# A change to a kernel

A Trainium2 kernel in raw Bass. Each change is traced through the code before it is run; then its result is given, and at the end why.

## The inputs

From the reference program:

~~~python
D_MODEL = 1024
BATCH = 1
SEQ = 128
DEPTH = 2
DEC_BATCH = 1
DEC_SEQ = 512
PAST_LEN = 128
GRID_W = 64
HEAD_DIM = 64
N_GROUPS = 4
GROUP_WIDTH = D_MODEL // N_GROUPS
N_HEADS = GROUP_WIDTH // HEAD_DIM
D_FF = ((8 * D_MODEL // 3 + 255) // 256) * 256
N_MOD = 9
GLA_RANK = 16
GLA_TAU = 16.0
CHUNK = 64
Q_BLOCK = 128
NA_KH = 8
NA_KW = 16
NA_QC = 16
NA_KCB = NA_QC + NA_KW
ROPE_BASE = 10000.0
EPS = 1e-6
SPLIT_SIZES = (GROUP_WIDTH,) * 4 + (2 * GLA_RANK,) + (GROUP_WIDTH,) * 3 + (GROUP_WIDTH,) * 4 + (2 * N_HEADS, 2 * N_HEADS) + (GROUP_WIDTH,) * 4
N_IN = sum(SPLIT_SIZES)
SPLIT_POINTS = tuple(int(s) for s in np.cumsum(SPLIT_SIZES)[:-1])
kernel_name = 'hybrid_diffusion_step'
~~~

The reference program's inputs, by name, type and shape:

~~~text
x_prompt: float32 [1, 128, 1024]
x_sample: float32 [1, 512, 1024]
cache_na_k: float32 [1, 2, 4, 128, 64]
cache_na_v: float32 [1, 2, 4, 128, 64]
state_gla: float32 [1, 2, 2, 4, 64, 64]
state_mlstm_C: float32 [1, 2, 2, 4, 64, 64]
state_mlstm_n: float32 [1, 2, 2, 4, 64]
state_mlstm_m: float32 [1, 2, 2, 4]
state_ret: float32 [1, 2, 2, 4, 64, 64]
c: float32 [1, 1024]
c_ctx: float32 [1024]
w_mod: float32 [2, 1024, 9216]
b_mod: float32 [2, 9216]
norm_w: float32 [2, 6, 1024]
ffn_w1: float32 [2, 2, 1024, 2816]
ffn_w3: float32 [2, 2, 1024, 2816]
ffn_w2: float32 [2, 2, 2816, 1024]
w_in: float32 [2, 1024, 3888]
w_out: float32 [2, 1024, 1024]
gla_w_a2: float32 [2, 2, 16, 256]
gla_b_a: float32 [2, 2, 256]
gla_norm_w: float32 [2, 64]
na_rpb: float32 [2, 4, 15, 31]
mlstm_b_i: float32 [2, 2, 4]
mlstm_b_f: float32 [2, 2, 4]
ret_decay: float32 [2, 2, 4]
ret_norm_w: float32 [2, 64]
~~~

## The kernel

This version passes the check below. Parts that the changes do not touch are left out, as marked.

~~~python
import concourse.bass as bass
from concourse import mybir
from contextlib import ExitStack
FP = mybir.dt.float32
FR = mybir.dt.float32r
ALU = mybir.AluOpType
ACT = mybir.ActivationFunctionType
AXX = mybir.AxisListType.X
P = 128
DM = 1024
KT = DM // P
SEQ, DEC = 128, 512
NTOK = SEQ + DEC
NT = NTOK // P
# ... lines 15 to 18 left out
HD = 64
NH = 4
# ... lines 21 to 31 left out
MOD_U = 3 * KT // 2
# ... lines 33 to 62 left out
def build(nc, I, O):
    ctx = ExitStack()
    with ctx:
# ... lines 66 to 68 left out
        def sem(name):
            s = ctx.enter_context(nc.semaphore(name))
            sems.append(s)
            return s
        xT = sb("xT", KT * NTOK)[:, :].rearrange("p (k n) -> p k n", k=KT)
# ... lines 74 to 76 left out
        modS = sb("modS", 9 * KT * 2)[:, :].rearrange("p (m c) -> p m c", c=2)
        gs_all = sb("gs", 3 * KT * 2)[:, :].rearrange("p (s m c) -> p s m c", s=3, c=2)
        gg_all = sb("gg", 3 * KT * 2)[:, :].rearrange("p (s m c) -> p s m c", s=3, c=2)
        cond = sb("cond", KT * 2)[:, :].rearrange("p (m c) -> p m c", c=2)
        rstd = sb("rstd", NTOK)
# ... lines 82 to 84 left out
        h2 = split_sb("h2", KT * NTOK)[:, :, :].rearrange("p s (k n) -> p s k n", k=KT)
        w_split = [split_sb(f"wsplit{i}", SLOT_W) for i in range(SLOTS)]
        ARENA_W = 20736
# ... lines 88 to 92 left out
        def C(name, parts=P):
            a, w = CONSTS[name]
            return const[0:parts, a:a + w]
        def W(name, parts=P):
            a, w = PARAMS[name]
            return par[0:parts, a:a + w]
# ... lines 99 to 102 left out
        sqb = area(2 * GF_T * NTOK, NTOK)
        mrow = area(2 * GF_T * NTOK + NTOK, 256)
        yT = tiles(area(ARENA_W - KT * NTOK, KT * NTOK), KT)
# ... lines 106 to 115 left out
        GX = rstd[:, :]
        GY = area(T0 + 4264, NTOK)
        GM = area(T0 + 4904, NTOK)
        GF = area(T0 + 5544, NTOK)
        GK = area(T0 + 6184, NTOK)
# ... lines 121 to 140 left out
        Dm = area(T0 + 3624, 1024).rearrange("p (z a f i) -> p z a f i", z=2, a=2, f=2)
        qdec = area(T0 + 4648, 512).rearrange("p (z f i) -> p z f i", z=2, f=2)
        qk2 = nc.alloc_sbuf_tensor_at("na_qk", [P, 2, 4 * NTOK], FR, offset=arena_at + 4 * 1280)[:, :, :]\
# ... lines 144 to 148 left out
        SB = [area(T0 + NTOK * i, NTOK) for i in (0, 1)]
        PT = area(T0 + 1280, NTOK)
        rpb = area(T0 + 1920, NH * 14 * HD)
        ident, ones = C("ident"), C("ones")
        causal = C("causal").rearrange("p (z i) -> p z i", z=2)
# ... lines 154 to 164 left out
        mtr_done = sem("mtr_done")
# ... lines 166 to 172 left out
        h_hi = sem("h_hi")
        cat_hi = sem("cat_hi")
        cat_split = sem("cat_split")
        init_loaded = sem("init_loaded")
        st_out = sem("st_out")
        na_out = sem("na_out")
        m_out = sem("m_out")
        unit_done = sem("unit_done")
# ... lines 181 to 186 stand in the diff
        hmul_ready = sem("hmul_ready")
        h_ready = sem("h_ready")
        silu_done = sem("silu_done")
        x_ready = sem("x_ready")
        gate_pre = sem("gate_pre")
        gate_sp = sem("gate_sp")
# ... lines 193 to 201 left out
        akt_done = sem("akt_done")
        akt_ready = sem("akt_ready")
        lg_ready = sem("lg_ready")
        lg_sp = sem("lg_sp")
        dec_ready = sem("dec_ready")
# ... lines 207 to 212 stand in the diff
        s_ready = sem("s_ready")
        p_done = sem("p_done")
        wl_done = sem("wl_done")
        w_ready = sem("w_ready")
        a_done = sem("a_done")
# ... lines 218 to 241 left out
        G_C, G_A, G_D = 0, 1, 2
# ... lines 243 to 255 left out
        with nc.Block() as block:
# ... lines 257 to 261 left out
            def _(act):
                act.dma_start(xT, I["x"]).then_inc(x_loaded, 16)
# ... lines 264 to 266 left out
        with nc.Fori(0, DEPTH) as l:
            with nc.Block() as block:
                @block.sync
                def _(sp):
# ... lines 271 to 277 left out
                    with sp.Fori(0, MOD_U // 2) as i:
                        for u in range(2):
                            load(u, SLOT_W, I["w_mod"][l, i * 2 + u], i)
                    for s, j in ((0, 0), (2, 1)):
                        for grp in range(2):
                            n = U_FFN[s] + grp * GRP_U[s]
                            f0 = j * FT + grp * GF_T
                            if s == 0:
                                m0 = MOD_U * (1 + grp)
                                load(n, SLOT_W, I["w_mod"][l, m0])
                                load(n + 1, SLOT_W, I["w13"][l, f0])
                                load(n + 2, SLOT_W, I["w_mod"][l, m0 + 1])
                                with sp.Fori(0, GF_T - 1) as i:
                                    load(n + 3, SLOT_W, I["w13"][l, i + (f0 + 1)], i, ds=1)
                                    load(n + 4, SLOT_W, I["w_mod"][l, i + (m0 + 2)], i)
                                n += GF_T + MOD_U
# ... lines 294 to 312 left out
                def _(pool):
                    def split(n, words, i=0, du=2):
# ... lines 315 to 320 left out
                        nc.gpsimd.tensor_scalar(w[:, 0], src, 1.0, 1.0, ALU.mult, ALU.mult).then_inc(pool_hi, 1)
# ... lines 322 to 345 left out
                def _(pe):
# ... lines 347 to 371 left out
                    def sums(v, n=None):
# ... lines 373 to 386 left out
                        if v:
                            pe.wait_ge(rstd_ready, v + 1)
# ... lines 389 to 401 left out
                    def first_products(s, base, blocks):
                        for k in range(KT):
                            pe.wait_ge(h_ready, KT * s + k + 1)
# ... lines 405 to 414 left out
                    def up(n, i=0, du=2, between=None):
# ... lines 416 to 420 left out
                        feature_major(base + 2 * BANK, value, h2).then_inc(unit_done, 1)
# ... lines 422 to 425 left out
                    def ffn(s, j):
                        for grp in range(2):
# ... lines 428 to 439 left out
                            if s == 0:
# ... lines 441 to 446 left out
                                n += GF_T + MOD_U
# ... lines 448 to 462 left out
                    def features(n, need=None, part=None):
                        base = claim(n)
                        w = split_ap(n, KT * 256).rearrange("p s (k m c) -> p s k m c", k=KT, m=2)
                        for m in range(2):
                            last = feature_major(base + 2 * m * BANK, w[:, :, :, m], h2, need=None if m else need)
# ... lines 468 to 470 left out
                    def tokens(n):
                        base = claim(n)
                        w = split_ap(n, KT * 256).rearrange("p s (k c) -> p s k c", k=KT)
                        for t in range(NT):
                            for k in range(KT):
                                last = three_pass(ps[:, base + t * GW:base + (t + 1) * GW],
                                                  [h2[:, p, k, t * P:(t + 1) * P] for p in range(2)],
# ... lines 478 to 485 left out
                    def scan_group(g, z, k2, q2, qi, kt, v, vw):
# ... lines 487 to 494 left out
                        def scores(t):
# ... lines 496 to 498 left out
                            if g == G_C:
                                for f, a in HEADS:
                                    row = z * 32 + 2 * f + a
                                    c = b + a * BANK + GW + f * P
                                    mm(ps[:, c:c + P], ident[:, row:row + 1].to_broadcast([P, P]),
                                       GY[:, t * P:(t + 1) * P], start=True, stop=True)
                            for f, a in HEADS:
                                rows = slice(a * HD, (a + 1) * HD)
                                c = b + a * BANK + f * P
                                last = mm(ps[:, c:c + P], k2[rows, f, t * P:(t + 1) * P],
                                          q2[rows, f, t * P:(t + 1) * P], start=True, stop=True)
                            last.then_inc(p_done, 1)
                        def output(t):
# ... lines 512 to 517 stand in the diff
                            own = t == 0 or g == G_C
                            for h, (f, a) in enumerate(HEADS):
                                last = mm(ps[:, o + h * vw:o + (h + 1) * vw], Asb[t % 2][:, a, f, :],
                                          v[:, t, h * vw:(h + 1) * vw], start=h == 0, stop=own,
                                          skip_group_check=True)
                            if t:
# ... lines 524 to 530 left out
                        if (g, z) == (G_C, 0):
                            pe.wait_ge(kt_ready, 2)
# ... lines 533 to 548 left out
                    for a, b in ((0, 3), (3, MOD_U // 2 - 1)):
# ... lines 550 to 556 left out
                    mod_turn(MOD_U - 1, MOD_U - 1)
# ... lines 558 to 568 left out
                    for t in range(NT):
                        for a, rows in enumerate((GX, GF, GM, GK)):
# ... lines 571 to 575 left out
                    for z in range(2):
                        for f in range(2):
                            c = 7 * BANK + (z * 2 + f) * NT
                            for a in range(2):
                                row = z * 32 + 2 * f + a
                                last = mm(ps[a * HD:(a + 1) * HD, c:c + NT],
                                          ident[0:64, row:row + 1].to_broadcast([64, HD]),
                                          small[0:64, 16:16 + NT], start=True, stop=True)
                    last.then_inc(gate_t, 1)
                    for z in range(2):
                        pe.wait_ge(kt_ready, z + 1)
# ... lines 587 to 621 left out
                    for t in range(NT):
                        if t >= 2:
                            pe.wait_ge(rt_evac, t - 1)
# ... lines 625 to 627 left out
                    pe.wait_ge(rt_evac, NT)
                    for z in range(2):
                        pe.wait_ge(kt_ready, 2 + z + 1)
                        if z:
                            pe.wait_ge(ot_done, R(G_D, 0, NT - 1))
                        scan_group(G_D, z, FM[:, 2:4, :], FM[:, 0:2, :], QD, tiles(ktD, NT), tiles(Vd, NT), HD)
                    pe.wait_ge(ot_done, R(G_D, 1, NT - 1))
# ... lines 635 to 640 left out
                    def na_scores(b):
# ... lines 642 to 645 left out
                        rows = slice(a * HD, (a + 1) * HD)
# ... lines 647 to 652 left out
                        else:
                            keys(c, [qk2[rows, p, 2 + f, P:NTOK] for p in range(2)])
# ... lines 655 to 696 left out
                def _(act):
# ... lines 698 to 701 left out
                    def norm(v, n0, per):
                        for k in range(KT):
                            if v % 2 == 0:
                                if v:
                                    act.wait_ge(x_ready, KT * (v // 2 - 1) + k + 1)
                                last = fn(yT[:, k, :], xT[:, k, :], ACT.Square)
                            else:
# ... lines 709 to 711 left out
                                    act.wait_ge(unit_evac, EV(n0 + k // per))
                                if k:
                                    act.wait_ge(acc_add, KT * (v // 2 + 1) + k)
                                last = fn(sqb, yT[:, k, :], ACT.Square)
                            last.then_inc(sq_ready, 1)
# ... lines 717 to 723 stand in the diff
                                last.then_inc(y_scaled, 1)
                        ln_exp()
                        act.wait_ge(ss_done, v + 1)
                        fn(halves(rstd[:, :]), acc(2 * BANK), ACT.Ln, scale=1.0 / DM, bias=eps)
                        act.drain()
                        fn(rstd[:, :], rstd[:, :], ACT.Exp, scale=-0.5).then_inc(rstd_ready, 1)
                    def modulate(s):
                        for k in range(KT):
                            act.wait_ge(hmul_ready, KT * s + k + 1)
                            for c, cols in enumerate((slice(0, SEQ), slice(SEQ, NTOK))):
                                last = fn(h2[:, 0, k, cols], yT[:, k, cols], ACT.Identity,
                                          bias=modS[:, 3 * KT * s + k, c:c + 1])
                            last.then_inc(h_hi, 1)
                    def ffn(s, j):
                        def one(n, i2, f, count, per):
                            act.wait_ge(a_lo, i2 * per + (count + 1))
                            act.wait_ge(unit_done, i2 * 2 + UD(n))
                            fn(halves(rstd[:, :]), acc(half(n)), ACT.Silu).then_inc(silu_done, 1)
                            act.wait_ge(unit_evac, i2 * 2 + EV(n))
                            fn(f, rstd[:, :], ACT.Copy).then_inc(a_hi, 1)
# ... lines 744 to 747 left out
                        for grp in range(2):
# ... lines 749 to 751 left out
                            if s == 0:
                                with act.Fori(0, GF_T) as i:
                                    one(n + 1, i, hi[:, bass.ds(i * NTOK, NTOK)], c, 1)
                            else:
                                with act.Fori(0, GF_T // 2) as i:
                                    for u in range(2):
                                        one(n + u, i, hi[:, bass.ds(i * (2 * NTOK) + u * NTOK, NTOK)], c + u, 2)
# ... lines 759 to 764 left out
                    def softplus(buf, n):
                        act.drain()
                        fn(buf, buf, ACT.Exp, scale=-1.0)
                        act.drain()
                        return fn(buf, buf, ACT.Ln, bias=1.0)
                    def head_rstd(c):
# ... lines 771 to 773 left out
                        act.drain()
# ... lines 775 to 778 left out
                    def cat_upper(k):
                        if k % 2 == 0:
                            act.wait_ge(cat_done, k // 2 + 1)
                        fn(h2[:, 0, k, :], catP[k // 2][:, k % 2, :], ACT.Copy).then_inc(cat_hi, 1)
# ... lines 783 to 863 left out
                    for z in range(2):
                        for h, (f, a) in enumerate(HEADS):
                            fn(Dm[:, z, a, f, :], diff[:, z, :], ACT.Exp, scale=lg[:, 4 * z + h:4 * z + h + 1])
# ... lines 867 to 870 left out
                    for t in range(NT):
                        act.wait_ge(rt_done, t + 1)
                        b = (t % 2) * BANK
                        fn(FM[:, :, t * P:(t + 1) * P], tiles(ps[:, b:b + BANK], 4), ACT.Copy).then_inc(rt_evac, 1)
                    for z in range(2):
                        state_in(G_D, z)
                        state_out(G_D, z)
# ... lines 878 to 886 left out
                    def probs(b):
                        n = P if b < NH else NTOK
# ... lines 889 to 891 left out
                    def turned(b):
                        n = P if b < NH else NTOK
# ... lines 894 to 918 left out
                def _(dve):
# ... lines 920 to 927 left out
                    normw = tiles(W("normw"), 6)
                    def mod_rows(n, i2):
                        dve.wait_ge(unit_done, i2 * 2 + UD(n))
                        V.tensor_copy(mrow[0:2, :], ps[0:2, half(n):half(n) + 256]).then_inc(mrow_ready, 1)
                    def mod_cols(n, q, i1=0):
                        dve.wait_ge(mtr_done, i1 + (q + 1))
                        m = i1 * 2 + 2 * q
# ... lines 935 to 946 stand in the diff
                        sq = sqb if v else yT[:, k, :]
                        if k == 0:
                            last = V.tensor_copy(rstd[:, :], sq)
                        else:
# ... lines 951 to 975 stand in the diff
                            if k < KT:
                                dve.wait_ge(y_scaled, KT * s + k + 1)
                                V.tensor_tensor(yT[:, k, :], yT[:, k, :], rstd[:, :], ALU.mult).then_inc(y_norm, 1)
                            if k:
                                dve.wait_ge(y_norm, KT * s + k)
                                V.tensor_tensor(xT[:, k - 1, :], xT[:, k - 1, :], yT[:, k - 1, :], ALU.add)\
                                    .then_inc(x_ready, 1)
                    def ffn(s, j):
                        lo, hi = (a2[:, p].rearrange("p k n -> p (k n)") for p in (1, 0))
                        def one(n, i2, at, count, per):
                            dve.wait_ge(silu_done, i2 * per + (count + 1))
                            V.tensor_tensor(halves(rstd[:, :]), halves(rstd[:, :]), acc(half(n) + 2 * BANK), ALU.mult)\
                                .then_inc(unit_evac, 1)
                            dve.wait_ge(a_hi, i2 * per + (count + 1))
                            V.tensor_tensor(lo[:, at], rstd[:, :], hi[:, at].bitcast(FP), ALU.subtract)\
                                .then_inc(a_lo, 1)
                        def down(n, i2, dst, grp):
# ... lines 993 to 996 left out
                            else:
                                last = V.tensor_tensor(dst, dst, acc(half(n)), ALU.add)
                            last.then_inc(unit_evac, 1)
                        y0 = ARENA_W - KT * NTOK
                        for grp in range(2):
                            n = U_FFN[s] + grp * GRP_U[s]
                            c = j * FT + grp * GF_T
                            q = MOD_U * (1 + grp)
                            if s == 0:
                                mod_rows(n, 0)
                                with dve.Fori(0, GF_T) as i:
                                    mod_cols(n, q, i)
                                    one(n + 1, i, bass.ds(i * NTOK, NTOK), c, 1)
                                    mod_rows(n + 2, i)
                                mod_cols(n + 2 * GF_T, q + GF_T)
                                n += GF_T + MOD_U
                            else:
                                with dve.Fori(0, GF_T // 2) as i:
                                    for u in range(2):
                                        one(n + u, i, bass.ds(i * (2 * NTOK) + u * NTOK, NTOK), c + u, 2)
                                one(n + GF_T - 1, 0, slice((GF_T - 1) * NTOK, GF_T * NTOK), c + GF_T - 1, 0)
                                n += GF_T
                            for u in range(2):
                                down(n + u, 0, yT[:, u, :], grp)
                            if grp:
                                add_square(2 * s + 1, 0)
                            with dve.Fori(0, KT // 2 - 1) as i:
                                for u in range(2):
                                    down(n + 2 + u, i, arena[:, bass.ds(i * (2 * NTOK) + (y0 + (2 + u) * NTOK), NTOK)],
# ... lines 1026 to 1029 left out
                    def evac_features(n, dst, scale=None):
# ... lines 1031 to 1035 left out
                        else:
                            last = V.tensor_scalar(dst, src, scale, None, ALU.mult)
                        last.then_inc(unit_evac, 1)
                    def evac_tokens(n, dst, scale=1.0):
# ... lines 1040 to 1045 left out
                        V.tensor_scalar(dst, src, scale, None, ALU.mult).then_inc(unit_evac, 1)
                    def scan_group(g, z, bmask, decay):
                        def attention(t):
# ... lines 1049 to 1071 left out
                            V.tensor_tensor(Asb[t % 2], pr, m, ALU.mult).then_inc(a_done, 1)
                        def output(t):
                            dve.wait_ge(o_done, R(g, z, t))
                            o = (6 + t % 2) * BANK
                            if g == G_C:
# ... lines 1077 to 1079 left out
                                else:
                                    inter = tiles(ps[:, (t % 2) * BANK:(t % 2) * BANK + 2 * SW], NH)
                                    V.tensor_tensor(CT[:, t], inter,
                                                    GT[:, t, 1, z * 32:z * 32 + NH].unsqueeze(2)
                                                    .to_broadcast([P, NH, HD + 1]), ALU.mult)
                                    dve.drain()
                                    V.tensor_tensor(CT[:, t], CT[:, t], out, ALU.add).then_inc(ot_done, 1)
                            elif z == 0:
                                V.tensor_copy(OT[:, t, :], ps[:, o:o + GW]).then_inc(ot_done, 1)
                            else:
                                V.tensor_tensor(OT[:, t, :], OT[:, t, :], ps[:, o:o + GW], ALU.add)\
# ... lines 1091 to 1094 left out
                        for t in range(NT):
                            dve.wait_ge(u_done, R(g, z, t))
                            u = tiles(ps[:, (t % 2) * BANK:(t % 2) * BANK + 2 * w], 2)
                            if g == G_A:
                                for f in range(2):
                                    last = V.scalar_tensor_tensor(Tst[:, t, f, 0:w], u[:, f, :],
                                                                  small[:, 106 + f * NT + t:107 + f * NT + t],
                                                                  bmask, ALU.mult, ALU.mult)
                            else:
                                last = V.tensor_tensor(Tst[:, t, :, 0:w], u,
                                                       bmask.unsqueeze(1).to_broadcast([P, 2, w]), ALU.mult)
# ... lines 1106 to 1109 left out
                        for a, b in zip(o[:-1], o[1:]):
                            dve.drain()
                            if a == o[0]:
                                dve.wait_ge(init_loaded, 16 * Z(g, z))
                            for f in range(2):
                                last = V.scalar_tensor_tensor(Sin[:, b, f, 0:w], Sin[:, a, f, 0:w], decay(f, a),
                                                              Tst[:, a, f, 0:w], ALU.mult, ALU.add)
                        if g == G_A:
                            dve.drain()
                            for f in range(2):
                                last = V.tensor_tensor(Tst[:, 1:NT, f, 0:w], Sin[:, 1:NT, f, 0:w],
                                                       small[:, 117 + f * NT:121 + f * NT].unsqueeze(2)
                                                       .to_broadcast([P, NT - 1, w]), ALU.mult)
# ... lines 1123 to 1129 left out
                    def cat_lower(k):
                        dve.wait_ge(cat_hi, k + 1)
                        V.tensor_tensor(h2[:, 1, k, :], catP[k // 2][:, k % 2, :], h2[:, 0, k, :].bitcast(FP),
                                        ALU.subtract).then_inc(cat_split, 1)
                    def head_norm(c, w, gate, centred):
                        heads = [P, NT * NH, HD]
                        sq = Tq
                        dve.drain()
                        if centred:
                            V.reduce_sum(small[:, 64:84], OTh, axis=AXX)
                            dve.drain()
                            V.tensor_scalar(small[:, 64:84], small[:, 64:84], 1.0 / HD, None, ALU.mult)
                            dve.drain()
                            V.tensor_tensor(OTh, OTh, small[:, 64:84].unsqueeze(2).to_broadcast(heads), ALU.subtract)
                            dve.drain()
                        dve.wait_ge(st_out, 16 * 2 * (c + 1))
                        V.tensor_tensor(sq, OTh, OTh, ALU.mult)
                        dve.drain()
                        V.reduce_sum(small[:, 64:84], sq, axis=AXX).then_inc(nrm_in, 1)
                        dve.wait_ge(nrm_out, c)
                        V.tensor_tensor(OTh, OTh, small[:, 64:84].unsqueeze(2).to_broadcast(heads), ALU.mult)
                        dve.drain()
                        V.tensor_tensor(OTh, OTh, w.unsqueeze(1).to_broadcast(heads), ALU.mult)
                        dve.drain()
                        dve.wait_ge(act_gate, c + 1)
                        V.tensor_tensor(OTh, OTh, gate.rearrange("p (a e) -> p a e", e=HD), ALU.mult)\
# ... lines 1156 to 1162 stand in the diff
                                mod_rows(2 * a + 1 + u, i)
# ... lines 1164 to 1179 stand in the diff
                    b0 = half(U_GATES)
                    gb = W("gb")
                    V.memset(GY[64:128, :], 0.0)
                    V.memset(GM[0:64, :], 0.0)
                    V.memset(GF[0:64, :], 0.0)
                    V.tensor_scalar(halves(GX[0:96, :]), acc(b0)[0:96], gb[0:96, 0:1], None, ALU.add)
                    V.tensor_scalar(halves(GY[0:64, :]), acc(b0 + 2 * BANK)[0:64], gb[0:64, 1:2], None, ALU.add)\
                        .then_inc(unit_evac, 1)
                    dve.drain()
# ... lines 1189 to 1196 left out
                    dve.drain()
                    V.tensor_tensor(GY[0:64, :], GY[0:64, :], GK[0:64, :], ALU.subtract)
                    dve.drain()
                    m0 = W("m0")
                    carry = C("carry")
                    for z, rows in enumerate((slice(0, NH), slice(32, 32 + NH))):
                        for cols, init in (((0, SEQ), 0.0), ((SEQ, NTOK), m0[rows, :])):
                            s = slice(*cols) if z == 0 else slice(cols[1] - 1, cols[0] - 1 if cols[0] else None, -1)
                            V.tensor_tensor_scan(out=GM[rows, s], data0=GY[rows, s], data1=GX[rows, s], initial=init,
                                                 op0=ALU.add, op1=ALU.max)
                        s = slice(None) if z == 0 else slice(None, None, -1)
                        V.tensor_tensor_scan(out=GF[rows, s], data0=carry[rows, :], data1=GY[rows, s], initial=0.0,
                                             op0=ALU.mult, op1=ALU.add)
                    dve.drain()
                    mlast, mprev, rlast, wprev = (small[0:64, a:a + NT] for a in (0, 5, 10, 16))
                    r0, r1 = slice(0, NH), slice(32, 32 + NH)
                    V.tensor_copy(mlast[r0], GM[r0, P - 1::P])
                    V.tensor_copy(small[32:36, 0:NT], GM[r1, 0::P])
                    V.tensor_copy(small[r0, 6:7], m0[r0])
                    V.tensor_copy(small[r1, 9:10], m0[r1])
                    V.tensor_copy(small[r0, 7:10], GM[r0, 2 * P - 1:4 * P:P])
                    V.tensor_copy(small[r1, 6:9], GM[r1, 2 * P:4 * P + 1:P])
                    V.tensor_tensor(GY[0:64, :], GF[0:64, :], GM[0:64, :], ALU.subtract)
                    V.tensor_tensor(GX[0:64, :], GX[0:64, :], GF[0:64, :], ALU.subtract)
                    dve.drain()
                    V.tensor_copy(rlast[r0], GY[r0, P - 1::P])
                    V.tensor_copy(small[32:36, 10:10 + NT], GY[r1, 0::P])
                    dve.drain()
                    V.tensor_tensor(tiles(GF[0:64, :], NT), tiles(GY[0:64, :], NT),
                                    mprev.unsqueeze(2).to_broadcast([64, NT, P]), ALU.add)
                    V.tensor_tensor(tiles(GK[0:64, :], NT), tiles(GX[0:64, :], NT),
                                    rlast.unsqueeze(2).to_broadcast([64, NT, P]), ALU.add)
                    V.tensor_tensor(wprev, rlast, mprev, ALU.add).then_inc(gate_log, 1)
                    dve.wait_ge(gate_cols, 1)
                    keys = ps[:, 4 * BANK:4 * BANK + 1280].rearrange("p (t h e) -> p t h e", t=NT, h=NH)
                    for z in range(2):
                        V.tensor_tensor(ktC[z].rearrange("p (t h e) -> p t h e", t=NT, h=NH), keys,
                                        GT[:, :, 3, z * 32:z * 32 + NH].unsqueeze(3).to_broadcast([P, NT, NH, HD]),
                                        ALU.mult).then_inc(kt_ready, 1)
                    for z in range(2):
                        scan_group(G_C, z, C("blockn"),
                                   lambda f, t: small[:, 24 + (2 * z + f) * NT + t:25 + (2 * z + f) * NT + t])
                        dve.drain()
# ... lines 1240 to 1242 left out
                        V.scalar_tensor_tensor(dt, den, -1.0, den, ALU.mult, ALU.max)
                        dve.drain()
                        V.tensor_tensor(dt, dt, GT[:, :, 2, z * 32:z * 32 + NH], ALU.max)
                        dve.drain()
                        V.reciprocal(d, d)
                        dve.drain()
                        num, inv = CT[:, :, :, 0:HD], dt.unsqueeze(3).to_broadcast([P, NT, NH, HD])
                        o4 = OT.rearrange("p t (h e) -> p t h e", h=NH)
                        if z == 0:
                            V.tensor_tensor(o4, num, inv, ALU.mult)
                        else:
                            V.tensor_tensor(num, num, inv, ALU.mult)
                            dve.drain()
                            V.tensor_tensor(o4, o4, num, ALU.add)
                        dve.drain()
                    dve.wait_ge(act_gate, 1)
                    V.tensor_tensor(OT, OT, tiles(Oc, NT), ALU.mult).then_inc(fin_ready, 1)
# ... lines 1260 to 1262 left out
                    for z in range(2):
                        dve.wait_ge(asp_done, z + 1)
                        V.scalar_tensor_tensor(Wk, QM.rearrange("p f n -> p (f n)"), 0.0, Wk, ALU.min, ALU.subtract)
                        dve.drain()
                        s = slice(None) if z == 0 else slice(None, None, -1)
                        for f in range(2):
                            V.tensor_tensor_scan(out=tiles(Bk, 2)[:, f, s], data0=carry, data1=tiles(Wk, 2)[:, f, s],
                                                 initial=0.0, op0=ALU.mult, op1=ALU.add)
                        dve.drain()
                        b3 = tiles(Bk, 2 * NT)
                        mid, end = (b3[:, :, 63], b3[:, :, P - 1]) if z == 0 else (b3[:, :, 64], b3[:, :, 0])
                        V.tensor_tensor(tiles(Wk, 2 * NT), b3, mid.unsqueeze(2).to_broadcast([P, 2 * NT, P]),
                                        ALU.subtract)
                        V.tensor_copy(small[:, 96:106], end)
                        V.tensor_tensor(small[:, 106:116], end, mid, ALU.subtract)
                        V.tensor_copy(small[:, 116:126], mid).then_inc(ad_ready, 1)
                        dve.wait_ge(ae_ready, z + 1)
                        V.tensor_tensor(QM, QM, FM[:, 0:2, :], ALU.mult)
                        V.tensor_tensor(KM, KM, FM[:, 2:4, :], ALU.mult).then_inc(aqk_ready, 1)
# ... lines 1282 to 1285 left out
                    dve.drain()
                    rope = C("rope").rearrange("p (t s e) -> p t s e", t=NT, s=2)
                    for t in range(NT):
                        x8 = tiles(RQK[:, t, :], 2 * NH)
                        V.tensor_tensor(tiles(rot1[:, t, :], 2 * NH), x8,
                                        rope[:, t, 0, :].unsqueeze(1).to_broadcast([P, 2 * NH, HD]), ALU.mult)
# ... lines 1292 to 1294 left out
                        for b in range(2):
                            V.tensor_tensor(r5[:, :, :, b, :], x5[:, :, :, 1 - b, :],
                                            s5[:, :, b, :].unsqueeze(1).to_broadcast([P, 2 * NH, 2, 16]), ALU.mult)
                    dve.drain()
                    V.tensor_tensor(RQK, rot1, rot2, ALU.add).then_inc(rot_ready, 1)
# ... lines 1300 to 1302 left out
                    dve.drain()
                    V.tensor_tensor(lg, lg, small[:, 144:156], ALU.subtract)
                    dve.drain()
                    pc = C("poscol")
                    for z in range(2):
                        last = V.tensor_scalar(small[:, 160 + 4 * z:164 + 4 * z], lg[:, 4 * z:4 * z + 4],
                                               pc[:, z:z + 1], None, ALU.mult)
                    last.then_inc(lg_ready, 1)
# ... lines 1311 to 1330 stand in the diff
                    V.tensor_copy(kc2[:, 0], kc)
                    def evac_split(n, f, scale):
                        dve.wait_ge(unit_done, UD(n))
                        src = ps[:, half(n):half(n) + 4 * BANK].rearrange("p (a n) -> p a n", a=4)[:, :, 0:HALF]
                        hi, lo = (qk2[:, p, f:f + 2, :].rearrange("p k n -> p (k n)")
                                  .rearrange("p (a n) -> p a n", a=4) for p in range(2))
                        V.tensor_scalar(hi, src, scale, None, ALU.mult)
                        if f:
                            V.tensor_copy(knew, src[:, 0::2, 0:P])
                        dve.drain()
                        V.scalar_tensor_tensor(lo, src, scale, hi.bitcast(FP), ALU.mult, ALU.subtract)\
                            .then_inc(unit_evac, 1)
                    evac_split(U_B, 0, QSCALE)
                    V.tensor_tensor(kc2[:, 1], kc, kc2[:, 0].bitcast(FP), ALU.subtract)
                    dve.wait_ge(rpb_loaded, 16)
                    r3 = rpb.rearrange("p (m c) -> p m c", c=HD)
                    V.tensor_tensor(r3, r3, C("namask").unsqueeze(1).to_broadcast([P, 14 * NH, HD]), ALU.add)
                    evac_split(U_B + 1, 2, 1.0)
                    evac_tokens(U_B + 2, tiles(Vn, NT))
                    dve.drain()
                    def na_in(b):
# ... lines 1352 to 1360 left out
                        else:
                            m = (h * 14 + 6 - 2 * (t - 1)) * HD
                            V.tensor_tensor(s[:, 0:DEC], ps[:, c:c + DEC], rpb[:, m:m + DEC], ALU.add)
                            V.tensor_copy(s[:, DEC:NTOK], ps[:, c + BANK:c + BANK + P]).then_inc(na_read, 1)
                            n = NTOK
                        dve.drain()
                        V.tensor_reduce(out=small[:, 176 + b:177 + b], in_=s[:, 0:n], op=ALU.max, axis=AXX,
                                        negate=True).then_inc(na_max, 1)
                    def na_outp(b):
# ... lines 1370 to 1372 left out
                        dve.drain()
                        o = (6 + b % 2) * BANK
                        last = V.tensor_scalar(OT[:, t, h * HD:(h + 1) * HD], ps[:, o:o + HD],
                                               small[:, 220 + b:221 + b], None, ALU.mult)
# ... lines 1377 to 1385 left out
                    dve.drain()
# ... lines 1387 to 1389 left out
                    for q in range(4):
                        if q < 3:
                            evac_features(U_OUT + q, yT[:, 2 * q:2 * q + 2, :])
                        else:
                            b = half(U_OUT + q)
                            dve.wait_ge(out_part, 1)
                            V.tensor_copy(halves(yT[:, 2 * q, :]), acc(b)).then_inc(out_evac, 1)
# ... lines 1397 to 1399 left out
                    V.tensor_copy(halves(yT[:, KT - 1, :]), acc(b + 2 * BANK)).then_inc(unit_evac, 1)
# ... lines 1401 to 1403 left out
                    norm_in(2)
# ... lines 1405 to 1410 left out
        with nc.Block() as block:
            @block.sync
            def _(sp):
                sp.dma_start(O["y"], xT).then_inc(y_out, 16)
                sp.wait_ge(y_out, 16)
def constants():
# ... lines 1417 to 1435 left out
    causal = np.stack([i[None] >= j, i[None] <= j], 1)
# ... lines 1437 to 1445 left out
def lay_out(v):
# ... lines 1447 to 1496 left out
    for h in range(NH):
        fa, a = h // 2, h % 2
        rows, cols = slice(a * HD, (a + 1) * HD), slice(a * HD, (a + 1) * HD)
# ... lines 1500 to 1517 left out
    I = {k: nc.dram_tensor("in_" + k, a.shape, FP, kind="ExternalInput").ap() for k, a in arrays.items()}
# ... lines 1519 to 1533 left out
~~~

## The check

Each version is built for the chip and then run in the instruction-level simulator with its race detector on. The run must end, and the outputs must be finite and agree with the reference within bounds. A version can fail by a data race, a semaphore race, a deadlock, NaN or inf, wrong values, a read of memory that it has not written, or a refusal by the build. The simulator fills memory that was never written with NaN and refuses most reads of bytes that still belong to an earlier tile.

## Change 1, to the kernel above

~~~diff
--- before.py
+++ after.py
@@ -181,6 +181,7 @@
         unit_evac = sem("unit_evac")
         par_loaded = sem("par_loaded")
         mod_ready = sem("mod_ready")
+        gate_ready = sem("gate_ready")
         sq_ready = sem("sq_ready")
         ss_done = sem("ss_done")
         rstd_ready = sem("rstd_ready")
@@ -207,6 +208,7 @@
         rot_ready = sem("rot_ready")
         rt_done = sem("rt_done")
         rt_evac = sem("rt_evac")
+        qd_ready = sem("qd_ready")
         kt_ready = sem("kt_ready")
         u_done = sem("u_done")
         t_done = sem("t_done")
@@ -512,6 +514,8 @@
                             pe.wait_ge(a_done, R(g, z, t))
                             if t == 1:
                                 pe.wait_ge(s_ready, Z(g, z))
+                                if g == G_D:
+                                    pe.wait_ge(qd_ready, z + 1)
                             if t >= 2:
                                 pe.wait_ge(ot_done, R(g, z, t - 2))
                             o = (6 + t % 2) * BANK
@@ -717,7 +721,7 @@
                             if v % 2:
                                 act.drain()
                                 if k == 0:
-                                    act.wait_ge(mod_ready, v // 2 + 1)
+                                    act.wait_ge(gate_ready, v // 2 + 1)
                                 for c, cols in enumerate((slice(0, SEQ), slice(SEQ, NTOK))):
                                     last = fn(yT[:, k, cols], yT[:, k, cols], ACT.Copy,
                                               scale=gg_all[:, v // 2, k, c:c + 1])
@@ -935,12 +939,15 @@
                         V.tensor_tensor(modS[:, bass.ds(m, 2), :], tiles(ps[:, half(n) + BANK:half(n) + BANK + 4], 2),
                                         par[:, bass.ds(m + PARAMS["bmod"][0], 2)]
                                         .unsqueeze(2).to_broadcast([P, 2, 2]), ALU.add).then_inc(unit_evac, 1)
+                    def mod_gates(s):
+                        m0 = 3 * KT * s
+                        g = normw[:, 2 * s + 1, :].unsqueeze(2).to_broadcast([P, KT, 2])
+                        V.scalar_tensor_tensor(gg_all[:, s], modS[:, m0 + 2 * KT:m0 + 3 * KT, :],
+                                               1.0 if s == 1 else 0.5, g, ALU.mult, ALU.mult).then_inc(gate_ready, 1)
                     def mod_scales(s):
                         m0 = 3 * KT * s
-                        g = lambda i: normw[:, i, :].unsqueeze(2).to_broadcast([P, KT, 2])
-                        V.scalar_tensor_tensor(gg_all[:, s], modS[:, m0 + 2 * KT:m0 + 3 * KT, :],
-                                               1.0 if s == 1 else 0.5, g(2 * s + 1), ALU.mult, ALU.mult)
-                        V.scalar_tensor_tensor(gs_all[:, s], modS[:, m0 + KT:m0 + 2 * KT, :], 1.0, g(2 * s),
+                        g = normw[:, 2 * s, :].unsqueeze(2).to_broadcast([P, KT, 2])
+                        V.scalar_tensor_tensor(gs_all[:, s], modS[:, m0 + KT:m0 + 2 * KT, :], 1.0, g,
                                                ALU.add, ALU.mult).then_inc(mod_ready, 1)
                     def add_square(v, k, i=0):
                         dve.wait_ge(sq_ready, i * 2 + (KT * v + k + 1))
@@ -951,25 +958,26 @@
                             dve.wait_ge(acc_add, i * 2 + (KT * ((v + 1) // 2) + k))
                             last = V.tensor_tensor(rstd[:, :], rstd[:, :], sq, ALU.add)
                         last.then_inc(acc_add, 1)
+                    def norm_step(s, k):
+                        parts = tuple(enumerate((slice(0, SEQ), slice(SEQ, NTOK))))
+                        if k < KT:
+                            for c, cols in parts:
+                                last = V.scalar_tensor_tensor(yT[:, k, cols], xT[:, k, cols], gs_all[:, s, k, c:c + 1],
+                                                              rstd[:, cols], ALU.mult, ALU.mult)
+                            last.then_inc(hmul_ready, 1)
+                        if k:
+                            m = k - 1
+                            dve.wait_ge(h_hi, KT * s + m + 1)
+                            for c, cols in parts:
+                                last = V.scalar_tensor_tensor(h2[:, 1, m, cols], yT[:, m, cols],
+                                                              modS[:, 3 * KT * s + m, c:c + 1],
+                                                              h2[:, 0, m, cols].bitcast(FP), ALU.add, ALU.subtract)
+                            last.then_inc(h_ready, 1)
                     def norm_in(s):
                         dve.wait_ge(mod_ready, s + 1)
                         dve.wait_ge(rstd_ready, 2 * s + 1)
-                        parts = tuple(enumerate((slice(0, SEQ), slice(SEQ, NTOK))))
                         for k in range(KT + 1):
-                            if k < KT:
-                                for c, cols in parts:
-                                    last = V.scalar_tensor_tensor(yT[:, k, cols], xT[:, k, cols],
-                                                                  gs_all[:, s, k, c:c + 1], rstd[:, cols],
-                                                                  ALU.mult, ALU.mult)
-                                last.then_inc(hmul_ready, 1)
-                            if k:
-                                m = k - 1
-                                dve.wait_ge(h_hi, KT * s + m + 1)
-                                for c, cols in parts:
-                                    last = V.scalar_tensor_tensor(h2[:, 1, m, cols], yT[:, m, cols],
-                                                                  modS[:, 3 * KT * s + m, c:c + 1],
-                                                                  h2[:, 0, m, cols].bitcast(FP), ALU.add, ALU.subtract)
-                                last.then_inc(h_ready, 1)
+                            norm_step(s, k)
                     def norm_out(s):
                         dve.wait_ge(rstd_ready, 2 * s + 2)
                         for k in range(KT + 1):
@@ -1156,7 +1164,7 @@
                             .then_inc(fin_ready, 1)
                     Tq = area(T0, 1280).rearrange("p (a e) -> p a e", e=HD)
                     mod_rows(0, 0)
-                    for a, b in ((0, 1), (1, 2), (2, MOD_U // 2 - 1)):
+                    for a, b in ((0, 1), (1, 2), (2, 3)):
                         with dve.Fori(0, b - a) as i:
                             for u in range(2):
                                 mod_cols(2 * a + u, 2 * a + u, i * 2)
@@ -1164,16 +1172,27 @@
                         if a < 2:
                             for k in range(a * KT // 2, (a + 1) * KT // 2):
                                 add_square(0, k)
-                    mod_cols(MOD_U - 2, MOD_U - 2)
-                    mod_rows(MOD_U - 1, 0)
-                    mod_cols(MOD_U - 1, MOD_U - 1)
+                    for n in range(6, 8):
+                        mod_cols(n, n)
+                        mod_rows(n + 1, 0)
                     dve.drain()
                     mod_scales(0)
-                    norm_in(0)
+                    dve.wait_ge(mod_ready, 1)
+                    dve.wait_ge(rstd_ready, 1)
+                    for n in range(8, MOD_U):
+                        for k in (2 * n - 16, 2 * n - 15):
+                            norm_step(0, k)
+                        mod_cols(n, n)
+                        if n + 1 < MOD_U:
+                            mod_rows(n + 1, 0)
+                    norm_step(0, KT)
+                    mod_gates(0)
                     ffn(0, 0)
                     dve.drain()
                     mod_scales(1)
                     mod_scales(2)
+                    mod_gates(1)
+                    mod_gates(2)
                     norm_out(0)
                     norm_in(1)
                     dve.wait_ge(unit_done, UD(U_GATES))
@@ -1311,20 +1330,21 @@
                     evac_tokens(U_D + 2, tiles(Vd, NT))
                     evac_tokens(U_D + 3, tiles(Gd, NT))
                     dve.wait_ge(dec_ready, 1)
-                    dm = Dm.rearrange("p z a f i -> p z (a f) i")
-                    V.tensor_tensor(dm, dm, causal.unsqueeze(2).to_broadcast([P, 2, 4, P]), ALU.mult)
-                    dve.wait_ge(rt_evac, NT)
                     for z in range(2):
                         if z:
                             dve.wait_ge(o_done, R(G_D, 0, NT - 1))
                         V.tensor_tensor(ktD.rearrange("p (t h e) -> p t h e", t=NT, h=NH),
                                         RQK[:, :, GW:2 * GW].rearrange("p t (h e) -> p t h e", h=NH),
                                         small[:, 160 + 4 * z:164 + 4 * z].unsqueeze(1).unsqueeze(3)
-                                        .to_broadcast([P, NT, NH, HD]), ALU.mult)
+                                        .to_broadcast([P, NT, NH, HD]), ALU.mult).then_inc(kt_ready, 1)
+                        if z == 0:
+                            dm = Dm.rearrange("p z a f i -> p z (a f) i")
+                            V.tensor_tensor(dm, dm, causal.unsqueeze(2).to_broadcast([P, 2, 4, P]), ALU.mult)
+                            dve.wait_ge(rt_evac, NT)
                         V.tensor_tensor(QD.rearrange("p f (t i) -> p f t i", t=NT),
                                         FM[:, 0:2, :].rearrange("p f (t i) -> p f t i", t=NT),
                                         qdec[:, z].unsqueeze(2).to_broadcast([P, 2, NT, P]), ALU.mult)\
-                            .then_inc(kt_ready, 1)
+                            .then_inc(qd_ready, 1)
                         scan_group(G_D, z, C("block"), lambda f, t: small[:, 168 + 2 * z + f:169 + 2 * z + f])
                     head_norm(2, W("rnw"), Gd, True)
                     kc = tiles(W("kc"), 2)
~~~

### Trace

1. Hunks, in order.
- Semaphores `gate_ready` and `qd_ready` are added.
- PE `output(t)`: at `t == 1`, `g == G_D`, a new wait `qd_ready >= z + 1`.
- ACT `norm`: the wait before reading `gg_all` moves from `mod_ready` to `gate_ready`.
- DVE: `mod_scales` keeps the `gs_all` write; new `mod_gates` writes `gg_all[:, s]` from `modS` and increments `gate_ready`.
- `norm_in` body moves into `norm_step(s, k)` with the same text.
- Opening loop: third range `(2, 5)` becomes `(2, 3)`.
- Units 6 to 11 are unrolled, `norm_step(0, k)` interleaved with units 8 to 11; `mod_gates(0)` follows `norm_step(0, KT)`; `mod_gates(1)`, `(2)` follow `mod_scales(2)`.
- G_D: `kt_ready` moves to the `ktD` write, the `QD` write increments `qd_ready`, the `Dm` mask and the `rt_evac` wait move into `z == 0`.

2. Constants. `KT = 8`, `MOD_U = 12`, `NT = 5`. `mod_cols(n, q)` writes `modS[:, 2q:2q+2]`. For `s = 0`: columns 0 to 7 shift, 8 to 15 scale, 16 to 23 gate.

3. Unit sequence on DVE. `mod_rows(0)`; loops a = 0, 1, 2 with one trip each: cols 0, rows 1, ..., cols 5, rows 6. Then n = 6: cols 6, rows 7; n = 7: cols 7, rows 8; n = 8 to 10: cols n, rows n+1; n = 11: cols 11. The order of `mrow_ready` and `unit_evac` increments equals the old one. For unit 7 the old call was `mod_rows(5 + u, i=1)`, waiting `i2 * 2 + UD(5)`; the new one waits `UD(7)`. `UD` and `half` are left out; the stride of two units per trip matches two counts per trip for these single-increment units.

4. `mod_scales(0)` reads `modS[:, 8:16]`, written by units 4 to 7. `dve.drain()` stands between `mod_cols(7, 7)` and it. `gs_all[:, 0]` is then covered by `dve.wait_ge(mod_ready, 1)`. `norm_step` reads `modS[:, m]`, m = 0 to 7, units 0 to 3, also before that drain. ACT `modulate` reads the same columns after `hmul_ready`, which follows the drain.

5. Interleave. n = 8: k = 0, 1; n = 9: 2, 3; n = 10: 4, 5; n = 11: 6, 7; then `norm_step(0, 8)`. All nine steps occur once: `hmul_ready` reaches 8, `h_ready` reaches 8.

6. Can the early `dve.wait_ge(rstd_ready, 1)` deadlock? It now comes before `mod_cols(8, 8)`. `rstd_ready` needs ACT's `wait_ge(ss_done, 1)`, so PE must issue `sums(0)` without needing the evacuation of unit 8. PE keeps `for a, b in ((0, 3), (3, MOD_U // 2 - 1))`, a split after three trips; the place of `sums(0)` lies in lines 550 to 556, which are left out. A split at 3 lies before unit 8. The `h_hi` waits depend on ACT `modulate(0)`, which waits only on `hmul_ready`. `mrow` and `yT` are disjoint areas by their offsets as far as printed. No cycle is shown by the printed lines.

7. Who wrote what `mod_gates(0)` reads, and what orders it? It reads `modS[:, 16:24]`, written by units 8 to 11. The last write is `mod_cols(11, 11)`, `modS[:, 22:24]`, which increments `unit_evac`. The DVE stream after it:
- `mod_rows` is skipped since `n + 1 < MOD_U` is false for n = 11;
- `norm_step(0, 8)`: `dve.wait_ge(h_hi, 8)`, two `scalar_tensor_tensor`, `h_ready`;
- `mod_gates(0)` reads `modS[:, 16:24]`.
There is no `dve.drain()` and no wait on `unit_evac` between. In the old code the line `dve.drain()` after `mod_cols(MOD_U - 1, MOD_U - 1)` ordered this read; that drain now stands after unit 7.

8. Does `h_hi >= 8` carry the order through ACT? `h_hi` count 8 comes from `modulate(0)` at k = 7, after `act.wait_ge(hmul_ready, 8)`. Count 8 of `hmul_ready` is raised by `norm_step(0, 7)`, issued before `mod_cols(11, 11)`. So that wait covers DVE work up to k = 7 only, which includes `mod_cols` 8, 9 and 10 at most, and not unit 11. The only other wait nearby, `mtr_done >= 12`, precedes the write itself. The Trainium skill, "VectorE: DVE Perf Modes", states that the per-op pipeline flush does not make a same-engine read-after-write safe and that the vendor's compiler treats it as needing a semaphore; it also notes that one intervening op removed the stale read in measurement. Two ops intervene here, so the values may come out right, but no semaphore or drain orders the write of `modS[:, 22:24]` with its read. This unordered pair exists on every schedule, in layer 0.

9. `mod_gates(1)`, `(2)` read `modS[:, 40:48]` and `[:, 64:72]`, written inside `ffn(0, 0)`; the `dve.drain()` after `ffn(0, 0)` closes these. ACT waits `gate_ready >= 1, 2, 3` for v = 1, 3, 5; three increments per layer, all from DVE in that order. Clearing per layer depends on the `sems` list, to which `sem()` appends.

10. G_D, PE side. `kt_ready` counts 3 and 4 now mean only `ktD` written. PE `scores` read `FM`, covered by `pe.wait_ge(rt_evac, NT)`. `QD` is read as `qi` under `if t:`, first at t = 1, after `qd_ready >= z + 1`. For z = 1 the `QD` and `ktD` rewrites follow `dve.wait_ge(o_done, R(G_D, 0, NT - 1))`, which covers PE's z = 0 reads.

11. G_D, DVE side. The `ktD` write now precedes `rt_evac >= 5`. It reads `RQK`, written by DVE with `rot_ready`; drains at lines after 1302 intervene. Whether `ktD` aliases bytes that PE or ACT still use before `rt_evac` depends on area definitions that are left out. The `Dm` mask still follows `dec_ready`; the call order of its reader `attention(t)` is left out, so what orders the two is not shown. `QD` reads `FM` after `rt_evac`, `qdec` after `dec_ready`.

12. Weighing. The printed lines show one unordered pair: `mod_cols(11, 11)` writing `modS[:, 22:24]` and `mod_gates(0)` reading it on DVE, with the only intervening wait tied to an earlier instruction. It arises early in layer 0, ahead of the G_D changes. A deadlock at `rstd_ready` rests on unseen lines and is not shown. The forecast is a data race reported on `modS`.

Verdict before the run: it fails with a data race (chance of passing: 30 in 100).

### Result

The version failed with a data race.

~~~text
RaceCondition: Single-core race (core 0)
READ(modS) without proper synchronization with prior op WRITE(modS) which is DVE instruction #65, but this READ is only synchronized with DVE instructions through #62.
Prior Instruction I-8017 : DVE TensorTensor wait:S[mtr_done]>=12 out=[dt.float32@modS_set+44:[[144, 128], [1, 4]]] in=[dt.float32@ps_set+2560:[[4096, 128], [1, 4]], dt.float32@par_set+22:[[779, 128], [1, 2], [0, 2]]] op=AluOpType.add  update:S[unit_evac]++1
Current Instruction I-8021 : DVE TensorScalarPtr out=[dt.float32@gg_set:[[48, 128], [1, 16]]] in=[dt.float32@modS_set+32:[[144, 128], [1, 16]], 0.5, dt.float32@par_set+80:[[779, 128], [1, 8], [0, 2]]] op0=AluOpType.mult reverse0=False op1=AluOpType.mult reverse1=False apply_transpose=False is_tensor_scalar_addr=False is_scalar_tensor_tensor=True is_tensor_tensor_scan=False negate_second_output=False  update:S[gate_ready]++1
~~~

## Trying a fix

Steps 7 and 8 found this fault. I-8017 is `mod_cols(11, 11)`, DVE #65, writing `modS` from offset 44; I-8021 is `mod_gates(0)`, reading offsets 32 to 47, synchronized only through #62. One `dve.drain()` directly before that call must supply the missing order.

~~~diff
--- before.py
+++ after.py
@@ -1187,4 +1187,5 @@
                             mod_rows(n + 1, 0)
                     norm_step(0, KT)
+                    dve.drain()
                     mod_gates(0)
                     ffn(0, 0)
~~~

The drain completes every earlier DVE write, including units 8 to 11, before the gate read. It adds no increment and cannot wait on another engine, so no count changes. `mod_gates(1)` and `mod_gates(2)` already follow a drain. The remaining risk is in the G_D part, which the failed run did not reach: `ktD` is now written before `rt_evac`, and its placement is left out. The `qd_ready` counts match their waits, so passing is favoured. Chance of passing: 82 in 100.

The patched version passed the check.

The run confirms that one `dve.drain()` before `mod_gates(0)` clears the reported race and that no other finding was behind it; the patched version was not run on a chip. The patch cures the fault by supplying the missing order. A drain right after the loop over units 8 to 11 would also order the pair. `ktD`'s placement was tested only within the whole version.

## Why change 1 failed

The rule comes from the message: a read needs a wait or drain that covers the earlier write, same engine included. Before the change, the `dve.drain()` after `mod_cols(MOD_U - 1, MOD_U - 1)` protected the gate product. On a chip the harm is unclear: "VectorE: DVE Perf Modes" in the Trainium skill reports that one intervening DVE op removed the stale read on trn2, which the checker does not credit.

The trace in hindsight. Steps 7 and 8 decided the case, and they hold.

Step 3 (`UD`, `half`), step 6 (place of `sums(0)`), step 9 (clearing through `sems`), step 10 (where PE reads `qi`) and step 11 (`ktD` aliasing, call order of `attention(t)`) rested on left-out lines. The patched version keeps all that these steps examined and adds one drain, so in the simulator the early `rstd_ready` wait does not deadlock and the G_D reordering raises no race.

To carry over. When a read, its writer on the same engine or the `dve.drain()` between them moves, find the last writer of those bytes and check that a drain on that engine or a wait that covers the write still stands between the write and the read; a wait relayed through another engine covers only instructions issued up to the increment it traces back to.
